# A change to a kernel

A Trainium2 kernel in raw Bass. Each change is traced through the code before it is run; then its result is given, and at the end why.

## The inputs

From the reference program:

~~~python
D_MODEL = 1024
BATCH = 1
SEQ = 256
DEPTH = 1
M_HEADS = 4
M_HEAD_DIM = 128
M_WIDTH = M_HEADS * M_HEAD_DIM
M_CONV = 4
M_CHUNK = 64
A_HEADS = 8
A_HEAD_DIM = 64
A_WIDTH = A_HEADS * A_HEAD_DIM
MOBA_BLOCK = 256
MOBA_TOPK = 3
Q_BLOCK = 64
ROPE_THETA = 10000.0
D_FF = ((8 * D_MODEL + 3 * 256 - 1) // (3 * 256)) * 256
N_MOD = 6
IN_SPLITS = (M_WIDTH, M_WIDTH, M_WIDTH, M_WIDTH, M_HEADS, M_HEADS, A_WIDTH, A_WIDTH, A_WIDTH, D_MODEL, D_MODEL)
D_IN = 4 * M_WIDTH + 2 * M_HEADS + 3 * A_WIDTH + 2 * D_MODEL
F_GATE_OFFSET = 4 * M_WIDTH + M_HEADS
RMS_EPS = 1e-6
POOL_WINDOWS = (2, 4, 8, 16)
N_POOL_GROUPS = len(POOL_WINDOWS)
POOL_GROUP_DIM = D_MODEL // 8
POOL_WIDTH = N_POOL_GROUPS * POOL_GROUP_DIM
SSD_WIDTH = D_MODEL
SSD_HEAD_DIM = 64
SSD_HEADS = SSD_WIDTH // SSD_HEAD_DIM
SSD_GROUPS = 2
HEADS_PER_GROUP = SSD_HEADS // SSD_GROUPS
SSD_STATE = 128
SSD_CONV = 4
SSD_CHUNK = 128
CONV_DIM = SSD_WIDTH + 2 * SSD_GROUPS * SSD_STATE
PEER_HEADS = 8
D_KEY = 256
def setup_inputs(seed=0):
    out = dict(first_inputs(seed))
    for name, value in second_inputs(seed + 1).items():
        if name != "x":
            out[name + "_2"] = value
    return out
def setup_inputs(seed=0):
    import zlib
    import numpy as np
    out = dict(_drawn_inputs(seed))
    spreads = {}
    factors = {'ada_b': 2.704,
     'norm1_g': 8.0,
     'norm2_g': 7.099,
     'conv_b': 64.0,
     'm_norm_g': 8.0,
     'norm_mix_2': 6.003,
     'norm_ffn_2': 22.064,
     'pool_b_2': 8.0,
     'pool_scale_2': 3.61,
     'conv_b_2': 21.836,
     'd_skip_2': 200.0,
     'ssd_norm_2': 36.118,
     'norm_final_2': 25.711}
    for name, (base, spread) in spreads.items():
        noise = np.random.default_rng([zlib.crc32(name.encode()), seed]).standard_normal(out[name].shape)
        drawn = base * np.exp(spread * noise) if base else spread * noise
        out[name] = jnp.asarray(drawn.astype(out[name].dtype))
    for name, factor in factors.items():
        out[name] = (out[name] * factor).astype(out[name].dtype)
    return out
~~~

## The kernel

This version passes the check below. Parts that the changes do not touch are left out, as marked.

~~~python
from contextlib import ExitStack, contextmanager
import concourse.bass as bass
from concourse import mybir
F32 = mybir.dt.float32
F32R = mybir.dt.float32r
I32 = mybir.dt.int32
U32 = mybir.dt.uint32
ALU = mybir.AluOpType
ACT = mybir.ActivationFunctionType
AX = mybir.AxisListType
P = 128
T = 256
NT = T // P
D = 1024
KC = D // P
# ... lines 16 to 37 left out
TOK_BLOCKS = 4
# ... lines 39 to 93 left out
    before = {c: c.n for c in per}
# ... lines 95 to 103 left out
        self.eng, self.sem, self.count = eng, sem, Count()
# ... lines 105 to 132 left out
def two_mixers_program(nc, x, c, c_2, pos, cols_in, bias_tok, pool_w, keys, ada, ada2, gates, tok, feat, proj,
                       wout, gateup, down, dt, win2, wout2, query, expert_down, expert_up, out):
    with ExitStack() as ctx:
# ... lines 136 to 138 left out
        def sem(name):
            if name not in sems:
                sems[name] = ctx.enter_context(nc.semaphore(name))
            return sems[name]
        psA = ctx.enter_context(nc.psum_tensor("psA", [P, BANKS, 512], F32))
# ... lines 144 to 160 left out
        ones = sb("ones", [P, P])
# ... lines 162 to 165 left out
        scale_cols = sb("scale_cols", [P, 2, KC])
        eps = sb("eps", [P, 1])
        late = sb("late", [P, 2304])
        taken = [0]
        def part(tensor, at, *shape):
            n = 1
            for s in shape:
                n *= s
            v = tensor[:, at:at + n]
            names = "abcd"[:len(shape)]
            if len(shape) > 1:
                v = v.rearrange(f"p ({' '.join(names)}) -> p {' '.join(names)}",
                                **{k: s for k, s in zip(names[1:], shape[1:])})
            return v
        def temp(*shape):
            at = taken[0]
            n = 1
            for s in shape:
                n *= s
            taken[0] += n
            assert taken[0] <= 32768, taken[0]
            return part(arena, at, *shape)
        ADA_SLOTS = 4
        ada_ring = temp(ADA_SLOTS, D)
        c_row = temp(2, D)
        BIAS_AT = taken[0]
        bias_rows = temp(2048)
        bias_hi, bias_lo = [at_place(n, ARENA + BIAS_AT + at, 512, F32R)[:, :]
# ... lines 194 to 199 stand in the diff
        v_tok = temp(NT, 512)
        v_ext = temp(NT, MH, MD + 1)
        xn = temp(KC, T)
        qkT = temp(2, 4, T)
        convT = temp(2 * MH, T)
        probs = temp(AH, 3 * P)
        probsT = temp(AH, 3 * P)
        trig = temp(4, NT, 32)
        assert taken[0] <= 32768
        y_tok = part(arena, 2 * KC * T, NT, D)
        nd = part(arena, ADA_SLOTS * D + 2 * D, NT * MH, MD + 1)
        TOKS_AT = ADA_SLOTS * D + 2 * D + 2048 + Z_N * T
        def split_in(name, at, n):
            return [at_place(name + k, ARENA + at + i * n * T, n * T, F32R)[:, :].rearrange("p (k t) -> p k t", t=T)
                    for i, k in enumerate(("_hi", "_lo"))]
        yaT = part(arena, TOKS_AT, 4, T)
        ymT = part(arena, TOKS_AT + 1024, MH, T)
        PROBS_AT = TOKS_AT + 2048 + 1024 + NT * MH * (MD + 1) + 2048 + 2048 + 2048
        y_hi, y_lo = split_in("y", PROBS_AT - 2048, 8)
        mw = part(xn.rearrange("p a b -> p (a b)"), 0, MH, 3 * P)
        F_AT = ADA_SLOTS * D + 2 * D + 2048
        fT = part(arena, F_AT, FC, T)
        f_hi, f_lo = [at_place(n, ARENA + at, FC * T, F32R)[:, :].rearrange("p (k t) -> p k t", t=T)
                      for n, at in (("f_hi", F_AT + FC * T), ("f_lo", TOKS_AT + 2048 + 1024 + 1032 + 2048))]
        assert F_AT + 2 * FC * T <= TOKS_AT + 2048 + 1024 + 1032
        after = ADA_SLOTS * D + 2 * D
        keysT = part(arena, after, 16, NK)
        z2T = part(arena, after + 2048, 24, T)
# ... lines 228 to 232 left out
        xs_tok = part(arena, at, NT, D)
        at += NT * D
# ... lines 235 to 253 left out
        mix_hi, mix_lo = split_in("mix", ADA_SLOTS * D + 4096, MIXC)
# ... lines 255 to 289 left out
        pick_a = part(late, 256, NT * QH, TOPK)
        pick_b = part(late, 512, NT * QH, TOPK)
        idx = part(late, 768, NT * QH, 2, TOPK)
        picked = part(late, 1280, 3, NT * QH * TOPK)
        picksT = part(late, 0, 3, T)
        work = part(spare, 0, NT, 2, NK)
        work2 = part(spare, 512, NT, NK)
        i16 = part(spare, 768, NT, 3, TOPK).bitcast(U32)
        v16 = part(spare, 864, NT, 2, TOPK)
        cand = part(spare, 1024, NT, TOPK, TOPK)
        cand2 = part(spare, 1536, NT, TOPK * TOPK)
        pick_ab = part(rinv, 0, NT * QH, TOPK).bitcast(U32)
        pick_u = part(mask_st, 0, NT * QH, TOPK).bitcast(U32)
        GROUPS = 2
        hot = part(spare, 0, GROUPS, 2, GROUP, NK)
        pick_ps = psD[:, IOTA_BANK, 0:T].rearrange("p (a k) -> p a k", k=TOPK)
        iota_ps = psD[:, IOTA_BANK, T:T + NK]
        def col(name, j=0, n=1, parts=P):
            a, w = COLS[name]
            assert j + n <= w
            return cols[0:parts, a + j:a + j + n]
        def sel(h, heads):
            return ident[0:heads, h:h + 1].broadcast_to([heads, P])
        raw_full = [sem(f"raw_full{s}") for s in range(SLOTS)]
        ada_full = [sem(f"ada_full{s}") for s in range(ADA_SLOTS)]
        hi_ready, lo_ready, half_used, ada_used = sem("hi_ready"), sem("lo_ready"), sem("half_used"), sem("ada_used")
        a_ready, a_drained = sem("a_ready"), sem("a_drained")
        d_ready, d_drained = sem("d_ready"), sem("d_drained")
# ... lines 318 to 329 stand in the diff
                units.n += 1
                if n >= SLOTS:
                    v = 2 * (n - SLOTS) + 2
                    sp.wait_ge(lo_ready, v if units.loop is None else units.loop * 2 + v)
                dst = raw[:, n % SLOTS * 1024:(n % SLOTS + 1) * 1024]
                if width < 1024:
                    dst = dst.rearrange("p (a n) -> p a n", n=width)
                sp.dma_start(dst, src).then_inc(raw_full[n % SLOTS], 16)
            def load_ada(src):
                n = adas.n
                adas.n += 1
                if n >= ADA_SLOTS:
                    sp.wait_ge(ada_used, adas.value(ADA_SLOTS))
                sp.dma_start(ada_ring[:, n % ADA_SLOTS, :], src).then_inc(ada_full[n % ADA_SLOTS], 16)
            def stream(src, n, beside=None):
                turns, rest = divmod(n, 4)
                with repeat(sp, turns, {units: 4, adas: 4} if beside else {units: 4}) as i:
                    for j in range(4):
                        load(src(i * 4 + j))
                        if beside:
                            load_ada(beside(i * 4 + j))
                for j in range(turns * 4, n):
                    load(src(j))
            tok_chunks = tok.rearrange("(b q) p n -> p b q n", b=TOK_BLOCKS)
            for kc in range(KC):
                load_ada(ada[kc])
                load_ada(ada[KC + kc])
                load(tok_chunks[:, 0:2, kc // 2, kc % 2 * 512:kc % 2 * 512 + 512], 512)
# ... lines 358 to 365 left out
            for u in range(Z_N):
# ... lines 367 to 369 left out
                if u == 12:
                    sp.dma_start(c_row[:, 1, :], c_2.broadcast_to([P, D])).then_inc(sem("c_in"), 16)
# ... lines 372 to 396 left out
            sp.wait_ge(d_drained, D_AT["down"] + 4)
            sp.dma_start(pool_wt, pool_w[:, :, :]).then_inc(sem("pool_w_in"), 16)
            sp.dma_start(keysT, keys[:, :, :]).then_inc(sem("keys_in"), 16)
# ... lines 400 to 406 left out
            for k in range(KC // 2):
                sp.wait_ge(sem("y_ready"), 2 * k + 2)
                sp.dma_start(out[:, 2 * k:2 * k + 2, :], mT[:, 2 * k:2 * k + 2, :]).then_inc(sem("out_stored"), 16)
            sp.wait_ge(sem("out_stored"), 16 * (KC // 2))
        @block.gpsimd
        def _(pool):
# ... lines 413 to 422 left out
            nc.gpsimd.memset(ones[:, :], 1.0).then_inc(sem("consts"), 1)
            halves = Count()
            def lower_weights(n_units):
                for _ in range(2 * n_units):
                    n = halves.n
                    halves.n += 1
                    pool.wait_ge(hi_ready, halves.value())
                    s = n % SLOTS
                    nc.gpsimd.tensor_tensor(w_lo[:, s * HALF:(s + 1) * HALF], raw[:, n % 8 * HALF:(n % 8 + 1) * HALF],
                                            w_hi[:, s * HALF:(s + 1) * HALF].bitcast(F32),
                                            ALU.subtract).then_inc(lo_ready, 1)
            def sum_heads():
                for k in range(1, KC // 2):
                    pool.wait_ge(sem("y_squares"), k + 1)
                    own(nc.gpsimd.tensor_tensor(xn2[:, 0:2, :], xn2[:, 0:2, :], xn2[:, 2 * k:2 * k + 2, :], ALU.add))
                nc.gpsimd.tensor_tensor(xn2[:, 0, :], xn2[:, 0, :], xn2[:, 1, :], ALU.add).then_inc(sem("y_sums"), 1)
            for first, n in ((0, DVE_FIRST), (DVE_LAST, MIX_FIRST + 2 - DVE_LAST),
                             (MIX_FIRST + 2, UNITS - DVE_LOWERS - MIX_FIRST - 2)):
                halves.n = 2 * first
                if first == MIX_FIRST + 2:
                    sum_heads()
                elif first:
                    pool.wait_ge(lo_ready, halves.n)
                lower_weights(n % 4)
                with repeat(pool, n // 4, {halves: 8}):
                    lower_weights(4)
        @block.scalar
        def _(act):
            A = Empty(act, psA, a_ready, a_drained)
            own = Own(act, sem("act_own"))
# ... lines 453 to 458 stand in the diff
            halves = Count()
            def next_stage():
                next_stage.n += 1
            next_stage.n = 0
            def split_half():
                n = halves.n
                halves.n += 1
                if n >= SLOTS:
                    act.wait_ge(half_used, halves.value(SLOTS) + next_stage.n)
                if n % 2 == 0:
                    at = 16 * (n // 8 + 1)
                    act.wait_ge(raw_full[n // 2 % SLOTS], at if halves.loop is None else halves.loop * 2 + at)
                nc.scalar.copy(w_hi[:, n % SLOTS * HALF:(n % SLOTS + 1) * HALF],
                               raw[:, n % 8 * HALF:(n % 8 + 1) * HALF]).then_inc(hi_ready, 1)
            def split(n_units=1):
                for _ in range(2 * n_units):
                    split_half()
            def table_of_roots():
                nc.scalar.activation(one_root, eps[:, 0:1], ACT.Sqrt)
            def square(src, sq, j, n, ready, signal):
                act.wait_ge(*ready)
                nc.scalar.activation(sq[:, j:j + n, :], src[:, j:j + n, :], ACT.Square,
                                     scale=D ** -0.5).then_inc(sem(signal), 1)
            def squares(src, sq, ready, signal="sq_ready"):
                for k in range(KC // 2):
                    square(src, sq, 2 * k, 2, ready(k), signal)
            def roots_of(name):
                if name == "ssq_both":
                    A.count.n += 1
                    act.wait_ge(a_ready, A_AT[name] + 1)
                    b = psA[:, A_AT[name] % BANKS, :]
                    sums = b[:, 0:2 * NT].rearrange("p (t c) -> p c t", c=2)
                    nc.scalar.activation(roots[:, 0, :], sums[:, 0, :], ACT.Sqrt,
                                         bias=eps[:, 0:1]).then_inc(sem("x_roots"), 1)
                    nc.scalar.activation(roots[:, 1, :], sums[:, 1, :], ACT.Sqrt,
                                         bias=eps_both).then_inc(sem("roots"), 1)
                else:
                    A.free(nc.scalar.activation(rms[:, :], A.bank()[:, 0:T], ACT.Sqrt, bias=eps[:, 0:1]))
            def norm_modulated(name, sq, shifts, ready=None):
                if ready:
                    squares(xT[:, :, :], sq, ready)
                roots_of(name)
                for j in range(KC):
                    norm_modulated.n += 1
                    act.wait_ge(sem("xn_ready"), norm_modulated.n)
                    nc.scalar.activation(h_hi[:, j, :], sq[:, j, :], ACT.Identity, bias=shifts[:, j:j + 1],
                                         scale=1.0).then_inc(sem("h_hi"), 1)
            norm_modulated.n = 0
            act.wait_ge(sem("eps_set"), 1)
            for k in range(KC // 2):
# ... lines 509 to 521 stand in the diff
            act.wait_ge(sem("angles"), 1)
            nc.scalar.activation(trig[:, 0:2, :, :], trig[:, 0:2, :, :], ACT.Sin).then_inc(sem("trig"), 1)
            def first_h(j):
                act.wait_ge(ada_used, 2 * j + 2)
                nc.scalar.activation(scale_cols[:, 0, j:j + 1], mods[:, 0, KC + j:KC + j + 1], ACT.Identity,
                                     bias=scale_b[:, j:j + 1], scale=col("norm1", j))
                own(nc.scalar.activation(mods[:, 0, j:j + 1], mods[:, 0, j:j + 1], ACT.Identity,
                                         bias=col("ada_b", j), scale=1.0))
                act.wait_ge(sem("x_inverted"), j + 1)
                own(nc.scalar.activation(xn[:, j, :], xn[:, j, :], ACT.Identity, bias=mods[:, 0, j:j + 1],
                                         scale=scale_cols[:, 0, j:j + 1]))
                nc.scalar.copy(h_hi[:, j, :], xn[:, j, :]).then_inc(sem("h_hi"), 1)
            act.wait_ge(sem("scale_b"), 1)
            for j in range(0, KC, 2):
                split(1)
                first_h(j)
# ... lines 538 to 543 stand in the diff
                nc.scalar.activation(r_e[0:n, :], r_abs[0:n, :], ACT.Exp, scale=-1.0).then_inc(sem("row_exp"), 1)
                if between:
                    between()
                act.wait_ge(sem("row_u"), k + 1)
                nc.scalar.activation(r_l[0:n, :], r_u[0:n, :], ACT.Ln).then_inc(sem("row_ln"), 1)
            split(1)
            for t in range(NT):
                A.free(nc.scalar.copy(v_tok[:, t, :], A.bank()))
            split(5)
            for t in range(NT):
                A.free(nc.scalar.copy(v_ext[:, t, :, 0:MD], A.bank().rearrange("p (h d) -> p h d", h=MH)))
            A.count.n += 1
            def qk_bias(j):
                split(1)
                at = D_AT["qk"] + j
                act.wait_ge(d_ready, at + 1)
                b = psD[:, at % BANKS, :]
                nc.scalar.activation(b[:, T:2 * T], b[:, 0:T], ACT.Identity,
                                     bias=col("b_feat", j)).then_inc(sem("qk_biased"), 1)
            split(1)
            qk_bias(0)
            log1p_exp(0, lambda: qk_bias(1))
            for j in range(2, 7):
                qk_bias(j)
            act.wait_ge(sem("m_rows"), 1)
            nc.scalar.activation(r_e[0:MH, :], r_t[0:MH, :], ACT.Exp, scale=-1.0).then_inc(sem("exp_m"), 1)
            qk_bias(7)
            def m_silu(first):
                for j in range(first, first + 4):
                    act.wait_ge(d_drained, D_AT["qk"] + j + 1)
                    nc.scalar.activation(convT[:, j, :], convT[:, j, :], ACT.Silu,
# ... lines 575 to 596 left out
            def upper_ym():
                for j in range(MH):
                    act.wait_ge(d_drained, D_AT["ymT"] + j + 1)
                    nc.scalar.copy(y_hi[:, j, :], ymT[:, j, :]).then_inc(sem("y_hi"), 1)
# ... lines 601 to 607 left out
            for u in range(8, Z_N):
# ... lines 609 to 611 left out
                if u in BESIDE_Z:
                    step, first = BESIDE_Z[u]
                    for j in range(first, first + 2):
                        b = A.bank()
                        if step == "qkT":
                            A.free(nc.scalar.copy(qkT[:, j % 2, j // 2, :], b[:, 0:T]))
                        elif step == "probsT":
                            A.free(nc.scalar.copy(probsT[:, j, :], b[:, 0:3 * P]))
                        else:
                            nc.scalar.copy(y_hi[:, MH + j, :], b[:, 0:T])
                            A.free(nc.scalar.copy(yaT[:, j, :], b[:, 0:T]))
# ... lines 623 to 626 left out
            c_to_banks()
            next_stage()
            def upper_m(j):
                act.wait_ge(d_drained, D_AT["proj"] + 2 * j + 2)
                nc.scalar.copy(h_hi[:, j, :], mT[:, j, :]).then_inc(sem("m_hi"), 1)
# ... lines 632 to 637 left out
            table_of_roots()
# ... lines 639 to 644 left out
            def f_upper(j):
                act.wait_ge(d_drained, j + (D_AT["up"] + 1))
                nc.scalar.copy(f_hi[:, j, :], fT[:, j, :]).then_inc(sem("f_hi"), 1)
            def gate(j):
                split(2)
                A.free(nc.scalar.activation(fT[:, j, :], A.bank()[:, 0:T], ACT.Silu))
# ... lines 651 to 659 left out
            for at, n, src in ((0, T, mask_st[:, :]), (T, P, mask_st[:, 0:P])):
                nc.scalar.copy(mask_r[:, at:at + n], src).then_inc(sem("decay_consts"), 1)
            nc.scalar.copy(ident_r, ident[:, :]).then_inc(sem("decay_consts"), 1)
            for at in (0, P, 2 * P):
                nc.scalar.copy(u_rows[0:LOW_ROWS + SH, at:at + P],
# ... lines 665 to 669 left out
            table_of_roots()
# ... lines 671 to 677 left out
            def xbc_silu(j):
                act.wait_ge(d_drained, D_AT["xbc"] + j + 1)
                nc.scalar.activation(xbcT[:, j, :], xbcT[:, j, :], ACT.Silu,
# ... lines 681 to 685 left out
            for at, n in ((0, 0), (T, P)):
                nc.scalar.copy(u_rows[0:SH, at:at + T - n], r_u[0:SH, n:T]).then_inc(sem("u_upper"), 1)
# ... lines 688 to 691 left out
            for j in range(KC):
                if j < KC - 1:
                    split(1)
                A.free(nc.scalar.activation(z2T[:, Z2_Z + j, :], A.bank()[:, 0:T], ACT.Silu))
# ... lines 696 to 699 left out
            for h in range(SH):
                if h % 2 == 0 and h // 2 < NPOOL:
                    A.free(nc.scalar.copy(z2T[:, Z2_POOL + h // 2, :], A.bank()[:, 0:T]))
# ... lines 703 to 710 left out
            def upper_mix(j):
                nc.scalar.copy(mix_hi[:, j, :], mixT[:, j, :]).then_inc(sem("mix_hi"), 1)
# ... lines 713 to 716 left out
            table_of_roots()
# ... lines 718 to 733 left out
            for j in range(2 * QH):
# ... lines 735 to 738 left out
                A.free(nc.scalar.copy(xn2[:, j % 4, :], b[:, 0:T]))
# ... lines 740 to 744 left out
            with repeat(act, EARLY // 4, {A.count: 4, halves: 8}) as i:
                for j in range(4):
                    activate(U[:, i * 4 + j, :])
                    nc.scalar.copy(U[:, i * 4 + (j + P - LATE), :], ones[:, :].unsqueeze(1).broadcast_to([P, 2, P]))
# ... lines 749 to 757 left out
            for j in range(P - LATE + EARLY, P, 2):
                nc.scalar.copy(arena[:, j * T:(j + 2) * T],
                               ones[:, :].unsqueeze(1).broadcast_to([P, 4, P])).then_inc(sem("last_ones"), 1)
# ... lines 761 to 767 left out
            def u_upper(j, slot):
                nc.scalar.copy(u_hi[:, slot, :], U[:, j, :]).then_inc(sem("u_hi"), 1)
# ... lines 770 to 782 left out
            for h in range(2):
                act.wait_ge(sem("y_banks"), 2 * h + 1)
                nc.scalar.copy(y_tok[:, 0, h * HALF:(h + 1) * HALF], psA[:, 2 * h, :]).then_inc(sem("y_first"), 1)
# ... lines 786 to 788 left out
        def _(dve):
# ... lines 790 to 798 left out
            def ada_block(which, j, c=None):
                n = ada_n.n
                ada_n.n += 1
                s = n % ADA_SLOTS
                at = 16 * (n // ADA_SLOTS + 1)
                dve.wait_ge(ada_full[s], at if ada_n.loop is None else ada_n.loop * 4 + at)
                V.scalar_tensor_tensor(out=ada_ring[:, s, :], in0=ada_ring[:, s, :], scalar=1.0,
                                       in1=c_row[:, which, :] if c is None else c, op0=ALU.mult, op1=ALU.mult,
                                       accum_out=mods[:, which, bass.ds(j, 1)]).then_inc(ada_used, 1)
# ... lines 808 to 816 left out
            def ada_bias(which, lo, hi, bias, blocks):
                dve.wait_ge(ada_used, blocks)
# ... lines 819 to 841 left out
            def norm_modulated(name, xn_, gain, shift):
# ... lines 843 to 854 left out
                if name == "ssq_both":
                    dve.sem_inc(a_drained, 1)
# ... lines 857 to 867 left out
                own(V.tensor_scalar(trig[:, 3, :, :], trig[:, 3, :, :], MAGIC, -MAGIC, ALU.add, ALU.add))
                for n, piece in enumerate(TWO_PI):
                    own(V.scalar_tensor_tensor(out=r, in0=trig[:, 3, :, :], scalar=-piece, in1=ang if n == 0 else r,
                                               op0=ALU.mult, op1=ALU.add))
                if quarter:
                    own(V.tensor_scalar(r, r, 1.5707963267948966, None, ALU.add))
                last = V.tensor_scalar(r, r, PI_BELOW, -PI_BELOW, ALU.min, ALU.max)
                if k == 0:
                    own(last)
            last.then_inc(sem("angles"), 1)
            V.scalar_tensor_tensor(out=scale_b, in0=col("ada_b", KC, KC), scalar=1.0, in1=col("norm1", 0, KC),
                                   op0=ALU.add, op1=ALU.mult).then_inc(sem("scale_b"), 1)
            rows = slice(0, TOK_BLOCKS)
            V.tensor_copy(block_r[rows, :], ident[rows, 0:TOK_BLOCKS]).then_inc(sem("bias_lo"), 1)
            dve.wait_ge(sem("bias_hi"), 1)
            V.tensor_tensor(bias_lo[rows, :], bias_rows[rows, 0:512], bias_hi[rows, :].bitcast(F32),
                            ALU.subtract).then_inc(sem("bias_lo"), 1)
            for k in range(2):
                dve.wait_ge(sem("x_squares"), 2 * k + 2)
                own(V.tensor_tensor(xn[:, 4 * k:4 * k + 2, :], xn[:, 4 * k:4 * k + 2, :],
                                    xn[:, 4 * k + 2:4 * k + 4, :], ALU.add))
            own(V.tensor_tensor(xn[:, 0:2, :], xn[:, 0:2, :], xn[:, 4:6, :], ALU.add))
            V.tensor_tensor(xn[:, 0, :], xn[:, 0, :], xn[:, 1, :], ALU.add).then_inc(sem("x_sums"), 1)
            def inverted(j):
                V.tensor_tensor(xn[:, j, :], xT[:, j, :], rinv[:, :], ALU.mult).then_inc(sem("x_inverted"), 1)
            def first_h_lo(j):
                dve.wait_ge(sem("h_hi"), j + 1)
                lower(h_lo[:, j, :], xn[:, j, :], h_hi[:, j, :], "h_lo")
# ... lines 896 to 908 stand in the diff
            norm_modulated.n = KC
            dve.wait_ge(sem("trig"), 1)
            Dr.count.n += 1
            for b in range(2):
                for t in range(NT):
                    bank = Dr.bank()
                    turned = bank.rearrange("p (g d) -> p g d", d=32)
                    dst = toks[:, t, b * 512:(b + 1) * 512]
                    cos, sin = [trig[:, z, t, :].unsqueeze(1).broadcast_to([P, 16, 32]) for z in range(2)]
                    V.tensor_tensor(dst.rearrange("p (g d) -> p g d", d=32), turned, cos, ALU.mult)
                    own(V.tensor_tensor(turned, turned, sin, ALU.mult))
                    d, s = [v.rearrange("p (h z d) -> p z h d", z=2, d=32) for v in (dst, bank)]
# ... lines 921 to 926 stand in the diff
            b = psA[:, A_AT["gates"] % BANKS, :]
            own(V.tensor_scalar(r_i[0:MH, :], b[0:MH, 0:T], col("b_i", parts=MH), None, ALU.add))
            own(V.tensor_scalar(r_f[0:MH, :], b[32:32 + MH, 0:T], col("b_f", parts=MH), None, ALU.add))
            dve.sem_inc(a_drained, 1)
            def log1p_exp(k, n, beside=None):
                V.scalar_tensor_tensor(out=r_abs[0:n, :], in0=r_f[0:n, :], scalar=-1.0, in1=r_f[0:n, :],
                                       op0=ALU.mult, op1=ALU.max).then_inc(sem("row_abs"), 1)
                dve.wait_ge(sem("row_exp"), k + 1)
                V.tensor_scalar(r_u[0:n, :], r_e[0:n, :], 1.0, None, ALU.add).then_inc(sem("row_u"), 1)
                if beside:
                    beside()
                dve.wait_ge(sem("row_u"), k + 1)
                own(V.tensor_scalar(r_t[0:n, :], r_u[0:n, :], -1.0, None, ALU.add))
                own(V.tensor_tensor(r_t[0:n, :], r_e[0:n, :], r_t[0:n, :], ALU.subtract))
                own(V.reciprocal(r_abs[0:n, :], r_u[0:n, :]))
                own(V.tensor_tensor(r_t[0:n, :], r_t[0:n, :], r_abs[0:n, :], ALU.mult))
                dve.wait_ge(sem("row_ln"), k + 1)
                own(V.tensor_tensor(r_l[0:n, :], r_l[0:n, :], r_t[0:n, :], ALU.add))
            def conv_pair(j, dst, weights, at, biased=None):
                w = COLS[weights][0]
                banks = []
                for k in range(2):
                    b = Dr.bank()
                    if biased is not None:
                        dve.wait_ge(biased, j + k + 1)
                    banks.append(b[:, at:at + T])
                for back in range(CONV):
                    for k in range(2):
# ... lines 955 to 984 left out
            dve.sem_inc(sem("m_cols"), 1)
            for h in range(AH):
# ... lines 987 to 991 left out
                if h % 2 == 1:
                    ada_block(0, h // 2 + 19)
# ... lines 994 to 996 left out
            for h in range(MH):
# ... lines 998 to 1000 left out
                dve.sem_inc(sem("m_args"), 1)
                if h % 2 == 1:
                    ada_block(0, h // 2 + 23)
# ... lines 1004 to 1014 left out
            for j in range(2):
                ada_block(0, 25 + j)
            for h in range(MH):
# ... lines 1018 to 1025 left out
                if h == 1:
                    for j in range(2):
                        ada_block(0, 27 + j)
# ... lines 1029 to 1037 left out
            ada_block(0, 29)
            dve.wait_ge(sem("m_rms"), 1)
            own(V.reciprocal(m_stat[:, 4, :], m_stat[:, 3, :]))
            V.tensor_tensor(nd[:, :, 0:MD], nd[:, :, 0:MD],
                            m_stat[:, 4, :].unsqueeze(2).broadcast_to([P, NT * MH, MD]),
# ... lines 1043 to 1048 left out
            ada_block(0, 30)
# ... lines 1050 to 1061 left out
            dve.wait_ge(sem("c_banks"), 4)
            for j in range(KC):
# ... lines 1064 to 1069 left out
                if 1 <= j < 4:
                    ada_block(0, j + 30, c_banks)
# ... lines 1072 to 1086 left out
            for j in range(KC):
# ... lines 1088 to 1091 left out
                if j < 6:
                    ada_block(0, j + 34, c_banks)
# ... lines 1094 to 1115 left out
            for j in range(FC):
                lower_weights()
                if 2 <= j:
                    ada_block(1, j - 2)
                lower_weights()
                up_chunk(j, j > 0)
                if j >= 2 and j % 2 == 1:
                    ada_block(1, j // 2 + 19)
# ... lines 1124 to 1126 left out
            for j in range(20):
                if j < 18:
                    ada_block(*((0, j + 40) if j < 8 else (1, j + 22)))
# ... lines 1130 to 1166 left out
            for j in range(4):
                t, side = divmod(j, 2)
                heads = slice(side * SH // 2, (side + 1) * SH // 2)
                Dr.free(V.tensor_tensor(
                    xs_tok[:, t, side * 512:(side + 1) * 512].rearrange("p (h d) -> p h d", d=SP),
                    Dr.bank().rearrange("p (h d) -> p h d", d=SP),
                    s_cols[:, 1, t, heads].unsqueeze(2).broadcast_to([P, SH // 2, SP]), ALU.mult))
            for g in range(SG):
                Dr.free(V.tensor_copy(cbT[:, g, :], Dr.bank()[:, 0:3 * P]), settle=True)
            def ssd_weights(j):
# ... lines 1177 to 1179 left out
                V.tensor_tensor(w, w, cbT[:, g, :].unsqueeze(1).broadcast_to([P, 2, 3 * P]),
# ... lines 1181 to 1231 left out
            dve.sem_inc(a_drained, 2)
            residual_all(mods[:, 1, 2 * KC:3 * KC])
            norm_modulated("ssq_ffn", xn2, scale_cols[:, 1, :], mods[:, 1, 3 * KC:4 * KC])
            for j in range(2 * QH):
                Dr.free(V.tensor_copy(scores[:, :, j, :], Dr.bank()[:, 0:NT * NK].rearrange("p (t n) -> p t n", t=NT)),
                        settle=j == 2 * QH - 1)
                if j % 2 == 0:
                    ada_block(1, j // 2 + 40)
            ada_bias(1, 5, 6, "ada_b2", 96)
            own(V.tensor_tensor_scan(iota_k, ones[:, :], mask_ts[:, 0:P], -1.0, ALU.add, ALU.max))
            def step(fn):
                for t in range(NT):
                    dve.wait_ge(own.sem, own.count.value(1))
                    dve.sem_inc(sem("top_steps"), 1)
# ... lines 1246 to 1254 left out
            with repeat(dve, QH, {own.count: NT * 20}) as h:
# ... lines 1256 to 1260 left out
                step(lambda t: V.tensor_tensor(cand[:, t, :, :],
                                               v16[:, t, 0, :].unsqueeze(2).broadcast_to([P, TOPK, TOPK]),
                                               v16[:, t, 1, :].unsqueeze(1).broadcast_to([P, TOPK, TOPK]), ALU.add))
# ... lines 1264 to 1269 left out
            for z in range(2):
# ... lines 1271 to 1273 left out
                for i in range(TOPK):
                    last = V.scalar_tensor_tensor(out=eq[:, i, :, :], in0=pick_ps, scalar=float(i),
                                                  in1=idx[:, :, z, i:i + 1].broadcast_to([P, NT * QH, TOPK]),
# ... lines 1277 to 1280 left out
            V.tensor_tensor(gates, top_v, top_v[:, :, 0:1].broadcast_to([P, NT * QH, TOPK]),
# ... lines 1282 to 1285 left out
            V.tensor_tensor(gates, gates, rsums.unsqueeze(2).broadcast_to([P, NT * QH, TOPK]),
# ... lines 1287 to 1291 left out
            def one_hots(t):
# ... lines 1293 to 1297 left out
                V.tensor_tensor(first, iota_ps.unsqueeze(1).broadcast_to([P, GROUP, NK]),
                                picksT[:, 0, bass.ds(t, GROUP)].unsqueeze(2).broadcast_to([P, GROUP, NK]),
# ... lines 1300 to 1360 left out
        def _(pe):
            A = Fill(pe, psA, a_ready, a_drained)
            Dr = Fill(pe, psD, d_ready, d_drained)
            mm = nc.tensor.matmul
# ... lines 1365 to 1377 left out
            def product(o, w, m, start, stop, opens=False):
                first = mm(o, w[0], m[0], start=start, stop=False, skip_group_check=True)
                if opens:
                    begun(first)
                mm(o, w[0], m[1], start=False, stop=False, skip_group_check=True)
                return mm(o, w[1], m[0], start=False, stop=stop, skip_group_check=True)
            def inverse_rows(o, diag, signal, n):
                for t in range(NT):
                    pe.wait_ge(sem(signal), n + t + 1)
                    last = mm(o[:, t * P:(t + 1) * P], ones[:, :], diag[:, t, :], start=True, stop=True)
                return last
            def ssq(src):
                b = A.bank()
                for j in range(KC):
# ... lines 1392 to 1394 left out
                    last = mm(b[:, 0:T], ones[:, :], src[:, j, :], start=j == 0, stop=j == KC - 1)
                A.full(last)
            def ssq_both(src, weights, between):
                b = A.bank()
                for j in range(KC):
# ... lines 1400 to 1402 left out
                    for t in range(NT):
                        last = mm(b[:, 2 * t:2 * t + 2], src[:, j, t * P:(t + 1) * P], weights[:, j, :],
# ... lines 1405 to 1424 left out
            def keep_clock(bank, n):
                for _ in range(n):
                    mm(bank[:, T:T + P], ones[:, :], ident[:, :], start=True, stop=True)
            def two_units(R0, R1, banks, rhs, ready):
                n = halves.n
                halves.n += 4
                def product_of(u, j):
# ... lines 1432 to 1438 left out
                    first = mm(o, w[0], m[0], start=j == 0, stop=False, skip_group_check=True)
                    second = mm(o, w[0], m[1], start=False, stop=False, skip_group_check=True)
                    third = mm(o, w[1], m[0], start=False, stop=j == KC - 1, skip_group_check=True)
# ... lines 1442 to 1476 left out
                        n = 4 * h + k
                        done = product(banks[n // 2][:, (n % 2) * T:(n % 2 + 1) * T],
                                       [part_[:, k * P:(k + 1) * P] for part_ in w], rhs,
                                       start=first and n % 2 == 0, stop=last, opens=k == 0)
                        if last and n % 2 == 1:
                            R.full(done)
            def row_blocks(n, rhs, ready, behind_first=None):
                banks = [Dr.bank() for _ in range(BANKS)]
                def one(k, first=False, last=False):
                    pe.wait_ge(*ready(k))
                    row_unit(banks, [part_[:, k, :] for part_ in rhs], first, last, Dr)
                one(0, first=True)
                if behind_first:
                    behind_first()
                turns, rest = divmod(n - 2, 4)
                with repeat(pe, turns, {halves: 8}) as i:
                    for j in range(4):
                        one(i * 4 + (j + 1))
                for j in range(rest):
                    one(turns * 4 + 1 + j)
                one(n - 1, last=True)
                stage_ends()
            pe.wait_ge(sem("consts"), 1)
            h_parts = (h_hi, h_lo)
            def tok_bank(R, block):
                b = R.bank()
                rows = slice(0, TOK_BLOCKS)
                for part_ in (bias_hi, bias_lo):
# ... lines 1505 to 1510 stand in the diff
            banks = [[tok_bank(Dr, 0) for _ in range(NT)], [tok_bank(Dr, 1)]] + banks
            pe.wait_ge(sem("x_sums"), 1)
            Dr.full(mm(ssq_bank[:, 0:T], ones[:, :], xn[:, 0, :], start=True, stop=True))
            banks[1].append(tok_bank(Dr, 1))
            def tok_half(block, kc):
                w = half()
                for t in range(NT):
                    last = product(banks[block][t], [part_[:, kc, t * P:(t + 1) * P] for part_ in h_parts], w,
                                   start=False, stop=kc == KC - 1, opens=t == 0)
                    if kc == KC - 1:
                        (Dr if block < 2 else A).full(last)
            for kc in range(KC):
                pe.wait_ge(sem("h_lo"), kc + 1)
# ... lines 1524 to 1529 stand in the diff
            unit(A, h_parts)
            columns(Dr, 2 * MH, h_parts, ends=False)
            def gate_cols():
                pe.wait_ge(sem("exp_m"), 1)
                b = Dr.bank()
                for k, src in ((0, r_i), (1, r_e)):
                    for t in range(NT):
                        at = (k * NT + t) * MH
                        last = nc.tensor.transpose(b[:, at:at + MH], src[0:MH, t * P:(t + 1) * P],
                                                   ident[0:MH, 0:MH])
                Dr.full(last)
            def turn_qk(j):
                pe.wait_ge(d_drained, D_AT["tok_qk"] + 2 * NT)
                b = A.bank()
                z, pr = j % 2, j // 2
                for t in range(NT):
                    last = nc.tensor.transpose(b[:, t * P:(t + 1) * P],
                                               toks[:, t, z * 512 + pr * P:z * 512 + (pr + 1) * P], ident[:, :])
                A.full(last)
            def attn_scores(h):
                pe.wait_ge(a_drained, MIXER_BANKS["qkT", 2 * (h // 2) + 1] + 1)
                lo = (h % 2) * AD
                q, k = qkT[lo:lo + AD, 0, h // 2, :], qkT[lo:lo + AD, 1, h // 2, :]
                b = Dr.bank()
                mm(b[:, 0:P], q[:, 0:P], k[:, 0:P], start=True, stop=True)
                Dr.full(mm(b[:, P:3 * P], q[:, P:T], k[:, 0:T], start=True, stop=True))
            def m_decay(h):
                pe.wait_ge(sem("neg_m"), 1)
                b = Dr.bank()
                Dr.full(mm(b[:, 0:T], sel(h, MH), r_f[0:MH, :], start=True, stop=True))
            def m_scores(h):
# ... lines 1561 to 1563 left out
                mm(b[:, 0:T], k[:, 0:P], q, start=True, stop=True)
                Dr.full(mm(b[:, T:3 * P], k[:, P:T], q[:, P:T], start=True, stop=True))
# ... lines 1566 to 1571 left out
            def attn_out(pr):
                b = A.bank()
                for z in range(2):
# ... lines 1575 to 1577 left out
                    mm(o[:, 0:T], v_tok[:, 0, h * AD:(h + 1) * AD], probsT[:, h, 0:T],
                       start=True, stop=False, skip_group_check=True)
                    last = mm(o[:, P:T], v_tok[:, 1, h * AD:(h + 1) * AD], probsT[:, h, T:3 * P],
                              start=False, stop=True, skip_group_check=True)
                A.full(last)
            def m_out(h):
# ... lines 1584 to 1586 left out
                mm(b[:, 0:MD + 1], mw[:, h, 0:P], v_ext[:, 0, h, :], start=True, stop=True)
                mm(b[:, MD + 1:2 * (MD + 1)], mw[:, h, P:T], v_ext[:, 0, h, :], start=True, stop=False)
                Dr.full(mm(b[:, MD + 1:2 * (MD + 1)], mw[:, h, T:3 * P], v_ext[:, 1, h, :], start=False, stop=True))
# ... lines 1590 to 1624 left out
            mm(b[:, 0:T], ones[:, :], xn[:, 0, :], start=True, stop=False)
            pe.wait_ge(sem("x_squared"), KC)
            A.full(mm(b[:, 0:T], ones[:, :], xn[:, KC - 1, :], start=False, stop=True))
# ... lines 1628 to 1654 left out
            def cb(g):
# ... lines 1656 to 1658 left out
                mm(b[:, 0:T], bs_[:, 0:P], cs_, start=True, stop=True)
                Dr.full(mm(b[:, T:3 * P], bs_[:, P:T], cs_[:, P:T], start=True, stop=True))
# ... lines 1661 to 1667 left out
            def ssd_decay(h):
                b = A.bank()
                rows = slice(0, LOW_ROWS + SH)
                mm(b[:, 0:3 * P], picks_r[rows, h:h + 1].broadcast_to([LOW_ROWS + SH, P]), u_rows[rows, :],
                   start=True, stop=False, skip_group_check=True)
                A.full(mm(b[:, 0:3 * P], ident_r, mask_r, start=False, stop=True, skip_group_check=True))
            def ssd_pair(j):
                pe.wait_ge(sem("ssd_w"), j + 1)
                b = Dr.bank()
                for z in range(2):
# ... lines 1678 to 1680 left out
                    mm(o[:, 0:T], xs_tok[:, 0, h * SP:(h + 1) * SP], w[:, 0:T], start=True, stop=False,
                       skip_group_check=True)
                    last = mm(o[:, P:T], xs_tok[:, 1, h * SP:(h + 1) * SP], w[:, T:3 * P], start=False, stop=True,
# ... lines 1684 to 1700 left out
            for g in range(NPOOL):
                pe.wait_ge(sem("pooled"), g + 1)
                b = Dr.bank()
                Dr.full(mm(b[:, 0:T], pool_wt[:, g, :], (pool_b, pool_a)[g % 2][:, g, 16:PADDED],
                           start=True, stop=True))
            def ssq_heads():
                b = A.bank()
                pe.wait_ge(sem("y_sums"), 1)
                A.full(mm(b[:, 0:T], ones[:, :], xn2[:, 0, :], start=True, stop=True))
# ... lines 1710 to 1712 left out
            def key_scores(j):
                pe.wait_ge(a_drained, A_AT["query"] + j + 1)
                b = Dr.bank()
                for t in range(NT):
                    last = mm(b[:, t * NK:(t + 1) * NK], xn2[:, j % 4, t * P:(t + 1) * P], keysT[:, j, :],
# ... lines 1718 to 1738 left out
            def spread(_):
# ... lines 1740 to 1749 left out
                for k in range(GROUP):
                    last = mm(b[:, k * NK:(k + 1) * NK], h[:, 0, k, :], h[:, 1, k, :], start=True, stop=True)
# ... lines 1752 to 1786 left out
def kernel(**inputs):
# ... lines 1788 to 1794 left out
    def columns(w):
        n = w.shape[1] // P
        return np.ascontiguousarray(w.reshape(KC, P, n, P).transpose(2, 1, 0, 3)).reshape(n, P, D)
    def padded(at):
        out = np.zeros((D, P), f32)
# ... lines 1800 to 1806 left out
    tok = np.ascontiguousarray(tok.reshape(4, 4, 2, P, 512).transpose(0, 1, 3, 2, 4)).reshape(16, P, D)
    w_gate, w_up = a["w_gate"][0], a["w_up"][0]
    gate_up = np.stack([w_gate.reshape(D, FC, P), w_up.reshape(D, FC, P)], axis=2).reshape(D, 2 * FF)
# ... lines 1810 to 1812 left out
    down = np.ascontiguousarray(down.transpose(1, 3, 2, 0)).reshape(P, P, D)
    keys = np.stack([a["sub_keys1_2"][0], a["sub_keys2_2"][0]], axis=1)
    half = np.arange(32, dtype=f32) / f32(32)
    per_part = {
# ... lines 1817 to 1826 left out
        "inv_freq": np.broadcast_to(np.power(f32(10000.0), -half).astype(f32), (P, 32)),
# ... lines 1828 to 1831 left out
    arrays = {
# ... lines 1833 to 1836 left out
        "bias_tok": np.stack([b_in[s] for s in tok_cols]),
# ... lines 1838 to 1841 left out
        "ada": np.ascontiguousarray(a["ada_w"][0].T).reshape(48, P, D),
        "ada2": np.ascontiguousarray(a["w_ada_2"][0].T).reshape(48, P, D),
# ... lines 1844 to 1848 left out
        "down": a["w_down"][0].reshape(FC, P, D),
        "win2": columns(win2),
        "wout2": a["w_out_2"][0].reshape(MIXC, P, D),
        "query": columns(a["w_query_2"][0]),
        "expert_down": down,
        "expert_up": a["expert_up_2"][0].reshape(P, P, D),
# ... lines 1855 to 1862 left out
    return np.ascontiguousarray(y.transpose(1, 0, 2).reshape(D, T).T)[None]
~~~

## The check

Each version is built for the chip and then run in the instruction-level simulator with its race detector on. The run must end, and the outputs must be finite and agree with the reference within bounds. A version can fail by a data race, a semaphore race, a deadlock, NaN or inf, wrong values, a read of memory that it has not written, or a refusal by the build. The simulator fills memory that was never written with NaN and refuses most reads of bytes that still belong to an earlier tile. The race detector takes semaphore waits and drains, with what follows from them, as order. Queue order serves between TensorE's matmuls and transposes, except in the row-tile case below; on another engine it does not order a compute instruction's write after an earlier compute instruction's read, whatever the distance. It also counts as data races, when nothing orders them, two engines on one PSUM bank and 32-partition quadrant, reads included; two matmuls from different row tiles of one tiling mode into one bank and quadrant; and two Pool instructions in which different Q7 cores both read or both write the same 16 partitions, the cores being counted from each operand's start partition. A wait on an engine's compute instruction covers its earlier compute instructions. Most reads of SBUF or PSUM bytes last written under another tensor's name are refused, padding included.

## Change 1, to the kernel above

~~~diff
--- before.py
+++ after.py
@@ -194,6 +194,7 @@
                             for n, at in (("bias_hi", 512), ("bias_lo", 1024))]
         block_r = at_place("block_r", ARENA + BIAS_AT + 1536, TOK_BLOCKS, F32R)[:, :]
         scale_b = bias_rows[:, 1540:1540 + KC]
+        c_one = c_row[0:1, 1, :]
         c_banks = psA[:, 2:4, :].rearrange("p b n -> p (b n)")
         zT = temp(Z_N, T)
         toks = temp(NT, 2 * 512)
@@ -318,12 +319,12 @@
         block = ctx.enter_context(nc.Block())
         @block.sync
         def _(sp):
+            sp.dma_start(c_one, c[:, :]).then_inc(sem("c_in"), 16)
             sp.dma_start(pos_i[:, :], pos[:, :]).then_inc(sem("pos_in"), 16)
+            sp.dma_start(bias_rows[0:TOK_BLOCKS, 0:512], bias_tok[:, :]).then_inc(sem("bias_in"), 16)
             sp.dma_start(cols[:, :], cols_in[:, :]).then_inc(sem("cols_in"), 16)
             for z in range(2):
                 sp.dma_start(xT[:, 4 * z:4 * z + 4, :], x[:, 4 * z:4 * z + 4, :]).then_inc(sem(f"x_in{z}"), 16)
-            sp.dma_start(c_row[:, 0, :], c.broadcast_to([P, D])).then_inc(sem("c_in"), 16)
-            sp.dma_start(bias_rows[0:TOK_BLOCKS, 0:512], bias_tok[:, :]).then_inc(sem("bias_in"), 16)
             units, adas = Count(), Count()
             def load(src, width=1024):
                 n = units.n
@@ -453,6 +454,8 @@
             def silu_c(k):
                 act.wait_ge(sem("c_in"), 16 * (k + 1))
                 nc.scalar.activation(c_row[:, k, :], c_row[:, k, :], ACT.Silu).then_inc(sem("c_act"), 1)
+            act.wait_ge(sem("c_in"), 16)
+            nc.scalar.activation(c_one, c_one, ACT.Silu).then_inc(sem("c_one"), 1)
             act.wait_ge(sem("bias_in"), 16)
             rows = slice(0, TOK_BLOCKS)
             nc.scalar.copy(bias_hi[rows, :], bias_rows[rows, 0:512]).then_inc(sem("bias_hi"), 1)
@@ -509,13 +512,11 @@
                 act.wait_ge(sem(f"x_in{k // 2}"), 16)
                 nc.scalar.activation(xn[:, 2 * k:2 * k + 2, :], xT[:, 2 * k:2 * k + 2, :], ACT.Square,
                                      scale=D ** -0.5).then_inc(sem("x_squares"), 1)
-            act.wait_ge(sem("c_in"), 16)
-            own(nc.scalar.activation(c_row[:, 0, :], c_row[:, 0, :], ACT.Silu))
+            table_of_roots()
             def c_to_banks():
                 for k in range(2):
                     nc.scalar.copy(c_banks[:, k * 512:(k + 1) * 512],
                                    c_row[:, 0, k * 512:(k + 1) * 512]).then_inc(sem("c_banks"), 1)
-            c_to_banks()
             act.wait_ge(d_ready, D_AT["ssq1"] + 1)
             nc.scalar.activation(rms[:, :], psD[:, D_AT["ssq1"] % BANKS, 0:T], ACT.Sqrt,
                                  bias=eps[:, 0:1]).then_inc(d_drained, 1)
@@ -538,6 +539,10 @@
                 split(1)
                 first_h(j + 1)
                 split(1)
+                if j == 4:
+                    for k in range(2):
+                        own(nc.scalar.copy(c_row[:, 0, k * 512:(k + 1) * 512], c_banks[:, k * 512:(k + 1) * 512]))
+                    act.sem_inc(sem("c_kept"), 1)
             def log1p_exp(k, between=None):
                 n = MH if k == 0 else SH
                 act.wait_ge(sem("row_abs"), k + 1)
@@ -896,13 +901,13 @@
             dve.wait_ge(sem("c_banks"), 2)
             for j in range(KC):
                 ada_block(0, j, c_banks)
+                if j >= 1:
+                    first_h_lo(j - 1)
+                ada_block(0, KC + j, c_banks)
                 if j == 0:
                     dve.wait_ge(d_drained, D_AT["ssq1"] + 1)
                     own(V.reciprocal(rinv[:, :], rms[:, :]))
                     inverted(0)
-                else:
-                    first_h_lo(j - 1)
-                ada_block(0, KC + j, c_banks)
                 if j < KC - 1:
                     inverted(j + 1)
             first_h_lo(KC - 1)
@@ -921,6 +926,7 @@
                     own(V.tensor_tensor(d[:, 0, :, :], d[:, 0, :, :], s[:, 1, :, :], ALU.subtract))
                     Dr.free(V.tensor_tensor(d[:, 1, :, :], d[:, 1, :, :], s[:, 0, :, :], ALU.add), settle=True)
             own(V.memset(r_s[0:SH, :], 0.0))
+            dve.wait_ge(sem("c_kept"), 1)
             for j in range(3):
                 ada_block(0, 2 * KC + j)
             dve.wait_ge(a_ready, A_AT["gates"] + 1)
@@ -1505,6 +1511,10 @@
                     mm(b, block_r[rows, block:block + 1].broadcast_to([TOK_BLOCKS, P]), part_[rows, :],
                        start=part_ is bias_hi, stop=False, skip_group_check=True)
                 return b
+            pe.wait_ge(sem("c_one"), 1)
+            for k in range(2):
+                mm(c_banks[:, k * 512:(k + 1) * 512], ones[0:1, :], c_one[:, k * 512:(k + 1) * 512],
+                   start=True, stop=True).then_inc(sem("c_banks"), 1)
             pe.wait_ge(sem("bias_lo"), 2)
             ssq_bank = Dr.bank()
             banks = [[tok_bank(A, 2) for _ in range(NT)]]
@@ -1524,6 +1534,7 @@
                 for block in ((2, 0, 1) if kc % 2 else (0, 1, 2)):
                     tok_half(block, kc)
             pe.wait_ge(ada_used, 2 * KC)
+            pe.wait_ge(sem("c_kept"), 1)
             banks.append([tok_bank(A, 3) for _ in range(NT)])
             for kc in range(KC):
                 tok_half(3, kc)
~~~

### Trace

1. Hunks in order.
 - `c_one = c_row[0:1, 1, :]`: row 0 of the second half of `c_row`, [1, 1024] fp32.
 - SP: the `c` broadcast into `c_row[:, 0, :]` becomes a one-row DMA into `c_one`, `c_in` +16. The bias DMA moves earlier.
 - ACT: waits `c_in` 16, Silu in place on `c_one`, `c_one` +1.
 - ACT: Silu of `c_row[:, 0, :]` and the first `c_to_banks()` go; `table_of_roots()` comes in.
 - ACT: at `j == 4`, two copies from `c_banks` (psA banks 2 and 3) to `c_row[:, 0, :]`, then `c_kept` +1.
 - DVE: `first_h_lo(j - 1)` and the second `ada_block` change places with the `rinv` work.
 - DVE: wait `c_kept` before `ada_block(0, 2 * KC + j)`.
 - PE: waits `c_one`, two K=1 matmuls into `c_banks`, `c_banks` +2.
 - PE: wait `c_kept` before the block 3 banks.

2. Start of the broadcast. `ones[0:1, :]` [1,128] and `c_one[:, k*512:...]` [1,512] are fp32 operands on partition 0, and the output is 512 fp32, one bank. `ones` is written by Pool under `consts`, which PE awaits above. `c_one` is written by DMA, then by ACT after `c_in` 16, then read by PE after `c_one` 1. Every byte has a writer before its first read, and `start=True` overwrites the bank.

3. Can the later `c_2` DMA at `u == 12` overwrite `c_one` too early? SP loads from the fifth unit on wait on `lo_ready`, fed by `hi_ready`. ACT's later splits wait on `half_used`, which stands for PE's use of halves, and PE issues those products after the broadcast. By `u == 12` SP has passed many such waits, so PE's read is behind it. `silu_c(1)` needs `c_in` 32, which both DMAs together give. The overwrite is ordered.

4. Semaphore `c_banks`. DVE's first wait, for 2, is met by PE's two increments. The later `c_to_banks()` on ACT adds two more for the wait on 4. ACT has by then awaited `ssq1` from PE, which follows the broadcasts, and has passed `first_h(7)`, whose `ada_used` wait for 16 shows DVE past its wait for 2. No mixing is possible there.

5. DVE reorder, run by hand. j=0: ada blocks n=0 and 1, wait for ssq1 drained, reciprocal, `inverted(0)`, `inverted(1)`. j=1: n=2, `first_h_lo(0)`, n=3, `inverted(2)`. j=6: n=12 (column 6), `first_h_lo(5)`, n=13 (column 14), `inverted(7)`. j=7: n=14 (column 7), `first_h_lo(6)`, n=15 (column 15), then `first_h_lo(7)`. ACT's `first_h(j)` needs `ada_used` 2j+2 and `x_inverted` j+1. For j=0 those are 2 and 1, both reached without `h_hi`. For j=5 they are 12 and 6, reached after n=11 and `inverted(5)`, and DVE needs only `h_hi` 5 by then. No cycle appears in this loop.

6. ACT loop around the new copies. The loop is j=0,2,4,6, with three `split(1)` calls in each trip. At j=4 it runs split, `first_h(4)`, split, `first_h(5)`, split, and then reads `c_banks` twice. Question: has DVE finished its reads of banks 2 and 3? `first_h(5)` executes `act.wait_ge(ada_used, 2 * j + 2)`, that is 12. Twelve done means n=0 to 11. All sixteen blocks in this DVE loop take `c_banks` as `in1`, so n=12 to 15 still read psA banks 2 and 3 across all partitions.

7. Does another chain hold ACT back until later blocks? The three splits of the j=4 trip are units 6, 7 and 8, halves 12 to 17. For n=17, `half_used` must reach 17-4+1=14, taking four half slots as the `raw` indexing `n % 8` and `n // 2 % SLOTS` indicates. PE uses three halves per kc, so half 13 belongs to kc=4, which needs `h_lo` 5, DVE's `first_h_lo(4)`. That sits in DVE trip j=5, before n=11. Unit 8's load comes after SP's `load_ada` for n=15, which awaits `ada_used` 12. Every chain stops at twelve or earlier.

8. Does a chain hold DVE back until the copies are done? n=12 follows `first_h_lo(4)`, which needs `h_hi` 5, signalled by ACT's `first_h(4)` before the copies. n=13 follows `first_h_lo(5)`, needing `h_hi` 6, signalled by `first_h(5)`, also before them. n=14 adds only `ada_full[2]`, an SP load. SP's kc=7 ada loads follow the unit 6 load, whose `lo_ready` value is 2*(6-4)+2=6, units 0 to 2, far earlier than the copies. Only n=15 comes after `first_h_lo(6)`, which needs `h_hi` 7, increment of `first_h(6)` and thus after the copies. DVE's `c_kept` wait stands after the whole loop.

9. So the DVE reads n=12, 13 and 14 of psA banks 2 and 3 and the ACT copies of the same banks have no order either way. The Trainium skill's PSUM page says that ScalarE and VectorE on one bank and quadrant at once collide, reads against reads included, with wrong data as a result. The check counts this as a data race. Both spans also meet in time easily: after `h_hi` 6 ACT has a split and its copies, while DVE runs n=13 and n=14.

10. Remaining places. Block 3's `tok_bank(A, 3)` overwrites banks 2 and 3 after `ada_used` 16 and `c_kept`, so both readers are finished. DVE's SBUF read of `c_row[:, 0, :]` follows `c_kept`; the copies go through `own`, whose body is not printed, and whether `act.sem_inc` follows their completion is not shown. `table_of_roots()` reads `eps` after `eps_set`. The values carried are the same activated `c`, and nothing grows in space.

11. Weighing. No certain hang or unwritten read was found. The unordered pair of step 9 is present on every schedule: ACT's copies at `j == 4` wait for twelve ada blocks while DVE reads the banks sixteen times. The forecast is a data race in the form of a PSUM bank conflict between ACT and DVE on psA banks 2 and 3.

Verdict before the run: it fails with a data race (chance of passing: 5 in 100).

### Result

The version failed with a data race.

~~~text
PsumBankConflict: PSUM bank conflict (core 0): Activation READ(psA) and the earlier DVE READ(psA) both use PSUM bank 2, partitions 0-31, and nothing orders them: the earlier instruction is DVE instruction #54 and engine Activation is only synchronized with DVE instructions through #50.
Prior Instruction I-3134 : DVE TensorScalarPtr wait:S[ada_full1]>=64 out=[dt.float32@arena_57_set+1024:[[32768, 128], [1, 1024]], dt.float32@mods_set+14:[[96, 128], [1, 1]]] in=[dt.float32@arena_57_set+1024:[[32768, 128], [1, 1024]], 1, dt.float32@psA_set+1024:[[2048, 128], [1, 1024]]] op0=AluOpType.mult reverse0=False op1=AluOpType.mult reverse1=False apply_transpose=False is_tensor_scalar_addr=False is_scalar_tensor_tensor=True is_tensor_tensor_scan=False negate_second_output=False  update:S[ada_used]++1
Current Instruction I-1168 : ACT TensorCopy out=[dt.float32@arena_57_set+4096:[[32768, 128], [1, 512]]] in=[dt.float32@psA_set+1024:[[2048, 128], [1, 512]]]  update:S[act_own]++1
~~~

## Trying a fix

Step 9 found this. DVE #54, with `ada_full1` at 64 and column 14, is block n=13 reading bank 2; Activation is synchronized only through #50. The copies need `ada_used` 16, which `first_h(7)` awaits in trip `j == 6`.

~~~diff
--- before.py
+++ after.py
@@ -540,5 +540,5 @@
                 first_h(j + 1)
                 split(1)
-                if j == 4:
+                if j == 6:
                     for k in range(2):
                         own(nc.scalar.copy(c_row[:, 0, k * 512:(k + 1) * 512], c_banks[:, k * 512:(k + 1) * 512]))
~~~

In trip 6 the copies follow the wait for sixteen blocks, so every DVE read of banks 2 and 3 precedes them. PE's block 3 and DVE's `c_row` reads still await `c_kept`. The splits before the copies need at most half 20, whose `h_lo` 7 needs no `c_kept`, so no cycle appears. What remains is a second fault hidden by the first, likely in the left-out bodies of `own` or `one_root`. Chance of passing: 86 in 100.

The patched version passed the check.

The run confirms that the sixteen-block wait clears the conflict and that no second fault shows; a chip run was not made. The patch cures the fault: ScalarE's copies now follow `first_h(7)`. It gives up their overlap with n=12 to 14 and puts `c_kept` later in ScalarE's program; n=15 was already ordered after the copies through `h_hi` 7. PE's `pe.wait_ge(ada_used, 2 * KC)` is now implied by `c_kept`. The forecast's doubts about `own` and `one_root` were guesses at left-out lines; the run bore out neither.

## Why change 1 failed

The deciding rule comes from the check: two engines on one PSUM bank and quadrant need an order, reads included. Before the change ScalarE did not read these banks while VectorE's sixteen blocks read them; it wrote them before VectorE's wait for `c_banks` 2, so that wait ordered the pair. ScalarE's drains of block 3 from these banks come after PE's wait for `ada_used` 16. The Trainium skill's PSUM page reports error 1004 and wrong data on trn2 when a ScalarE read and a VectorE read overlap there, so a chip can be harmed.

The trace in hindsight. The trace's forecast was right. Step 6 decided it, with 12 blocks awaited of 16, and steps 8 and 9 completed it. Step 7's "Unit 8's load comes after SP's `load_ada` for n=15" is false. PE takes blocks 0, 1, 2 for even kc and 2, 0, 1 for odd kc, so unit 1 is block 2 and SP's loop must load three units for every two kc, the third likely in its left-out lines. Unit 8 is then the load of blocks 0 and 1 at kc=5, after `load_ada` for n=11, which awaits `ada_used` 8. For the same reason step 8's unit 6 is not the last load before the kc=7 ada loads: unit 10 is, with `lo_ready` 14, which needs units 0 to 6, all split before the copies. Both conclusions stand. Step 10 left open whether `act.sem_inc` follows the copies' completion. The patched version keeps that same `own` and `act.sem_inc` form, so the checker accepts it there.

To carry over. When a new engine starts to read a PSUM bank that another engine reads in a loop, check each read of that loop: it must be ordered before the new read, as by a semaphore count awaited there that covers it, or after the new read, since two engines' reads in one bank and quadrant also need an order.
